# A change to a kernel

A Trainium2 kernel in Tile. Each change is traced through the code before it is run; then its result is given, and at the end why.

## The inputs

From the reference program:

~~~python
D_MODEL = 1024
BATCH = 1
SEQ = 2048
DEPTH = 1
CHUNK = 64
N_PREV_CHUNKS = 8
BAND = N_PREV_CHUNKS + 1
D_MIX = D_MODEL
HEAD_DIM = 64
ATTN_WIDTH = D_MIX // 2
N_ATTN_HEADS = ATTN_WIDTH // HEAD_DIM
CONV_WIDTH = D_MIX // 4
CONV_K = 3
POOL_WIDTH = D_MIX - ATTN_WIDTH - CONV_WIDTH
POOL_WINDOWS = (2, 4, 8, 16)
N_POOL_GROUPS = len(POOL_WINDOWS)
POOL_GROUP = POOL_WIDTH // N_POOL_GROUPS
REL_CLIP = 128
D_IN = 3 * ATTN_WIDTH + 3 * CONV_WIDTH + POOL_WIDTH
D_FF = 4 * D_MODEL
EPS = 1e-6
NEG_INF = -1e30
kernel_name = "hybrid_chunked_attn_conv_pool_trunk"
_drawn_inputs = setup_inputs
def setup_inputs(seed: int = 0) -> dict:
    key = jax.random.key(seed)
    ks = jax.random.split(key, 13)
    f32 = jnp.float32
    L = DEPTH
    x = jax.random.normal(ks[0], (BATCH, SEQ, D_MODEL), f32)
    norm1_g = 1.0 + 0.05 * jax.random.normal(ks[1], (L, D_MODEL), f32)
    w_in = jax.random.normal(ks[2], (L, D_MODEL, D_IN), f32) * D_MODEL ** -0.5
    q_norm_g = 1.0 + 0.05 * jax.random.normal(ks[3], (L, HEAD_DIM), f32)
    k_norm_g = 1.0 + 0.05 * jax.random.normal(ks[4], (L, HEAD_DIM), f32)
    rel_bias = 0.1 * jax.random.normal(ks[5], (L, N_ATTN_HEADS, 2 * REL_CLIP + 1), f32)
    conv_w = jax.random.normal(ks[6], (L, CONV_K, CONV_WIDTH), f32) * CONV_K ** -0.5
    pool_w = jax.random.normal(ks[7], (L, N_POOL_GROUPS, POOL_GROUP, POOL_GROUP), f32) * POOL_GROUP ** -0.5
    pool_scale = 0.5 + 0.1 * jax.random.normal(ks[8], (L, POOL_WIDTH), f32)
    w_out = jax.random.normal(ks[9], (L, D_MIX, D_MODEL), f32) * D_MIX ** -0.5
    norm2_g = 1.0 + 0.05 * jax.random.normal(ks[10], (L, D_MODEL), f32)
    w_mlp1 = jax.random.normal(ks[11], (L, D_MODEL, D_FF), f32) * D_MODEL ** -0.5
    w_mlp2 = jax.random.normal(ks[12], (L, D_FF, D_MODEL), f32) * D_FF ** -0.5
    return {"x": x, "norm1_g": norm1_g, "w_in": w_in, "q_norm_g": q_norm_g,
            "k_norm_g": k_norm_g, "rel_bias": rel_bias, "conv_w": conv_w,
            "pool_w": pool_w, "pool_scale": pool_scale, "w_out": w_out,
            "norm2_g": norm2_g, "w_mlp1": w_mlp1, "w_mlp2": w_mlp2}
def setup_inputs(seed=0):
    import zlib
    import numpy as np
    out = dict(_drawn_inputs(seed))
    spreads = {}
    factors = {'q_norm_g': 8.0, 'k_norm_g': 8.0, 'rel_bias': 8.0}
    for name, (base, spread) in spreads.items():
        noise = np.random.default_rng([zlib.crc32(name.encode()), seed]).standard_normal(out[name].shape)
        drawn = base * np.exp(spread * noise) if base else spread * noise
        out[name] = __import__('jax').numpy.asarray(drawn.astype(out[name].dtype))
    for name, factor in factors.items():
        out[name] = (out[name] * factor).astype(out[name].dtype)
    return out
~~~

## The kernel

This version passes the check below.

~~~python
from contextlib import ExitStack
import concourse.bass as bass
import concourse.tile as tile
from concourse import mybir
from concourse.masks import make_identity
from concourse._compat import with_exitstack
F32 = mybir.dt.float32
F32R = mybir.dt.float32r
F16 = mybir.dt.float16
BF16 = mybir.dt.bfloat16
AF = mybir.ActivationFunctionType
ALU = mybir.AluOpType
AX = mybir.AxisListType
PSUM = bass.MemoryType.PSUM
DRAM = bass.MemoryType.DRAM
P = 128
D = 1024
S = 2048
H = 8
HD = 64
FF = 4096
EPS = 1e-6
NEG = -1e30
TB = 512
NB = S // TB
NT = TB // P
KT = D // P
TM = 1024
PSC = 16384.0
WOPS, RAWS, TMPS = 12, 7, 7
C_G1, C_G2, C_QG, C_KG, C_CW, C_PS, C_FB = 0, 8, 16, 17, 18, 24, 26
NCOL = 34
AHEAD = 1500
WIN = (2, 4, 8, 16)
def weave(tc, main, side):
    n = 0
    while True:
        with tc.high_priority(offset=AHEAD):
            if next(main, StopIteration) is StopIteration:
                break
        for _ in range(3 if n == 0 else n % 2):
            next(side, None)
        n += 1
    for _ in side:
        pass
@with_exitstack
def trunk(ctx, tc, xT, cols, cinv, w_qkv, w_cp, w_out, w1, w2, nbias, pool_w, outT):
    nc = tc.nc
    sc, ve, te, gp, sy = nc.scalar, nc.vector, nc.tensor, nc.gpsimd, nc.sync
    const = ctx.enter_context(tc.tile_pool(name="const", bufs=1))
    dram = ctx.enter_context(tc.tile_pool(name="dram", bufs=1, space=DRAM))
    sm = ctx.enter_context(tc.tile_pool(name="sm", bufs=2))
    low, high = ExitStack(), ExitStack()
    psd = low.enter_context(tc.tile_pool(name="psd", bufs=2, space=PSUM))
    psa = high.enter_context(tc.tile_pool(name="psa", bufs=1, space=PSUM, side="right"))
    wraw = low.enter_context(tc.tile_pool(name="wraw", bufs=3))
    wsp = low.enter_context(tc.tile_pool(name="wsp", bufs=5))
    po = low.enter_context(tc.tile_pool(name="po", bufs=1))
    p1 = high.enter_context(tc.tile_pool(name="p1", bufs=1, side="right"))
    scr = high.enter_context(tc.tile_pool(name="scr", bufs=3, side="right"))
    hd = high.enter_context(tc.tile_pool(name="hd", bufs=2, side="right"))
    def pd(name, tag="d"):
        if tag == "d":
            return psd.tile([P, 512], F32, tag="d", name=name)
        return psa.tile([P, 512], F32, tag=tag, bufs=2, name=name)
    def pbig(name, tag):
        return psa.tile([P, 2, 512], F32, tag=tag, bufs=1, name=name)
    ident = const.tile([P, P], F32, name="ident")
    make_identity(nc, ident)
    col = const.tile([P, NCOL], F32, name="col")
    sy.dma_start(col, cols)
    cin = const.tile([P, 2, 16], F32, name="cin")
    sy.dma_start(cin, cinv)
    ones = const.tile([P, 1], F32, name="ones")
    ve.memset(ones, 1.0)
    ones16 = const.tile([P, 1], BF16, name="ones16")
    ve.memset(ones16, 1.0)
    qgs = const.tile([P, 1], F32, name="qgs")
    ve.scalar_tensor_tensor(out=qgs, in0=col[:, C_QG : C_QG + 1], scalar=0.125, in1=col[:, C_KG : C_KG + 1], op0=ALU.mult, op1=ALU.mult)
    x2d = dram.tile([KT, P, S], F32, name="x2d")
    r2d = dram.tile([NB, P, TB], F32, name="r2d")
    bd = dram.tile([H, P, 640], F32, name="bd")
    kd = dram.tile([H, P, S], F32, name="kd")
    vd = dram.tile([2, H, P, NT * 3 * HD], BF16, name="vd")
    def load_w(src, name, shape):
        raw = wraw.tile([P, 512], F32, tag="raw", name="r" + name)
        sy.dma_start(raw, src)
        w = wsp.tile([P, 2, 512], F32R, tag="w", name=name)
        sc.copy(w[:, 0], raw)
        ve.tensor_tensor(out=w[:, 1], in0=raw, in1=w[:, 0].bitcast(F32), op=ALU.subtract)
        return w.rearrange("p s (a b) -> p s a b", a=shape)
    def mm3(out, ah, al, bh, bl, start, stop):
        te.matmul(out, ah, bh, start=start, stop=False)
        te.matmul(out, ah, bl, start=False, stop=False)
        te.matmul(out, al, bh, start=False, stop=stop)
    def rsqrt(pool, a, n, tag):
        s = pool.tile([P, n], F32, tag=tag + "s", name=tag + "s")
        sc.activation(s, a, AF.Sqrt)
        r = pool.tile([P, n], F32, tag=tag + "r", name=tag + "r")
        ve.reciprocal(r, s)
        t = pool.tile([P, n], F32, tag=tag + "t", name=tag + "t")
        ve.tensor_tensor(out=t, in0=r, in1=r, op=ALU.mult)
        ve.tensor_tensor(out=t, in0=t, in1=a, op=ALU.mult)
        ve.tensor_scalar(t, t, -0.5, 1.5, op0=ALU.mult, op1=ALU.add)
        ve.tensor_tensor(out=r, in0=r, in1=t, op=ALU.mult)
        return r
    def scratch(name):
        return scr.tile([P, 512], F32, tag="s", name=name)
    pw = p1.tile([P, 2, 2, P], F32R, name="pw")
    pwr = scratch("pwr")
    sy.dma_start(pwr[:, :256], pool_w)
    pwv = pwr[:, :256].rearrange("p (j n) -> p j n", j=2)
    sc.copy(pw[:, 0], pwv)
    ve.tensor_tensor(out=pw[:, 1], in0=pwv, in1=pw[:, 0].bitcast(F32), op=ALU.subtract)
    z = p1.tile([P, 2, 2 + TB], F32, name="z")
    uh = p1.tile([P, 2, 16 + TB], F32, name="uh")
    ve.memset(z[:, :, 0:2], 0.0)
    ve.memset(uh[:, :, 0:16], 0.0)
    def bias_tables():
        for h in range(H):
            t = hd.tile([P, 640], F32, tag="bias", bufs=2, name=f"bi{h}")
            ve.memset(t[:, :384], 0.0)
            ve.memset(t[64:128, 0:64], NEG)
            nb = scratch(f"nb{h}")
            sy.dma_start(nb[:, :256], nbias[h])
            ve.tensor_scalar(t[:, 384:640], nb[:, :256], col[:, C_FB + h : C_FB + h + 1], None, op0=ALU.subtract)
            ve.memset(t[0:64, 576:640], NEG)
            sy.dma_start(bd[h], t)
    def sumsq(acc, src, first, pool):
        if first:
            sc.activation(acc, src, AF.Square)
        else:
            q = pool.tile([P, TB + 16], F32, tag="win", bufs=2, name="sq")[:, :TB] if pool is scr else pool.tile([P, 512], F32, tag="sq", bufs=1, name="sq")
            sc.activation(q, src, AF.Square)
            gp.tensor_tensor(out=acc, in0=acc, in1=q, op=ALU.add)
    def token_cols(acc, name):
        t = pd(name)
        for i in range(NT):
            te.matmul(t[:, i : i + 1], acc[:, i * P : (i + 1) * P], ones, start=True, stop=True)
        c = sm.tile([P, NT], F32, tag="ms", name=name + "c")
        ve.tensor_scalar(c, t[:, :NT], 1.0 / D, EPS, op0=ALU.mult, op1=ALU.add)
        return c
    def row_bcast(cs, name):
        t = pd(name)
        for i in range(NT):
            te.matmul(t[:, i * P : (i + 1) * P], cs[:, i : i + 1].broadcast_to([P, P]), ident, start=True, stop=True)
        return t
    cn = const.tile([P, FF // P], F32, name="cn")
    sq2 = const.tile([P, 64], F32, name="sq2")
    def survey():
        def norms(ft, sqs):
            t = pd(f"cn{ft}")
            for half in range(2):
                for kk in range(4):
                    te.matmul(t[:, 0:1], sqs[half][:, kk], ones16, start=half + kk == 0, stop=half == 1 and kk == 3)
            ve.tensor_copy(cn[:, ft : ft + 1], t[:, 0:1])
        last = None
        for ft in range(FF // P):
            sqs = []
            for half in range(2):
                raw = scr.tile([P, 512], F32, tag="x", bufs=3, name=f"pr{ft}_{half}")
                sy.dma_start(raw, w1[ft, half])
                q = scr.tile([P, 4, P], BF16, tag="pq", bufs=4, name=f"pq{ft}_{half}")
                sc.activation(q.rearrange("p a b -> p (a b)"), raw, AF.Square)
                sqs.append(q)
            if last:
                norms(*last)
            last = (ft, sqs)
            yield
        norms(*last)
        for i in range(64):
            raw = scr.tile([P, 512], F32, tag="x", bufs=3, name=f"ps{i}")
            sy.dma_start(raw, w2[i // 16, (i // 2) % 8, i % 2])
            q = scr.tile([P, 512], BF16, tag="pq", bufs=4, name=f"pt{i}")
            sc.activation(q, raw, AF.Square, accum_out=sq2[:, i : i + 1])
            if i % 2:
                yield
    surveyed = survey()
    g2s = const.tile([P, KT], F32, name="g2s")
    sw = const.tile([P, 2], F32, name="sw")
    beta = const.tile([P, 1], F32, name="beta")
    def scales():
        for _ in surveyed:
            pass
        m = const.tile([P, 4], F32, name="m")
        gg = const.tile([P, KT], F32, name="gg")
        ve.tensor_reduce(out=m[:, 0:1], in_=cn, axis=AX.X, op=ALU.max)
        ve.tensor_tensor(out=gg, in0=col[:, C_G2 : C_G2 + KT], in1=col[:, C_G2 : C_G2 + KT], op=ALU.mult)
        ve.tensor_reduce(out=m[:, 1:2], in_=gg, axis=AX.X, op=ALU.max)
        ve.tensor_reduce(out=m[:, 2:3], in_=sq2, axis=AX.X, op=ALU.max)
        for i in range(3):
            t = pd(f"mx{i}")
            te.matmul(t[:, :P], m[:, i : i + 1].broadcast_to([P, P]), ident, start=True, stop=True)
            ve.tensor_reduce(out=m[:, i : i + 1], in_=t[:, :P], axis=AX.X, op=ALU.max)
        ve.tensor_scalar(m[:, 0:3], m[:, 0:3], 1.05, 1e-30, op0=ALU.mult, op1=ALU.max)
        p = const.tile([P, 3], F32, name="p")
        sc.activation(p, m[:, 0:3], AF.Sqrt)
        big = const.tile([P, 3], F32, name="big")
        ve.tensor_scalar(big, p, 16777216.0, None, op0=ALU.mult)
        ve.tensor_tensor(out=p, in0=big, in1=p, op=ALU.add)
        ve.tensor_tensor(out=p, in0=p, in1=big, op=ALU.subtract)
        ve.reciprocal(big, p)
        ve.tensor_scalar(sw[:, 0:1], big[:, 0:1], 8192.0, None, op0=ALU.mult)
        ve.tensor_scalar(sw[:, 1:2], big[:, 2:3], 8192.0, None, op0=ALU.mult)
        ve.tensor_scalar(g2s, col[:, C_G2 : C_G2 + KT], big[:, 1:2], 256.0, op0=ALU.mult, op1=ALU.mult)
        ve.tensor_tensor(out=m[:, 3:4], in0=p[:, 0:1], in1=p[:, 1:2], op=ALU.mult)
        ve.tensor_tensor(out=m[:, 3:4], in0=m[:, 3:4], in1=m[:, 3:4], op=ALU.mult)
        ve.tensor_scalar(m[:, 3:4], m[:, 3:4], 2.0**-17, None, op0=ALU.mult)
        ve.tensor_tensor(out=beta, in0=m[:, 3:4], in1=p[:, 2:3], op=ALU.mult)
    def block(b, prev_out):
        t0 = b * TB
        xgs = [p1.tile([P, 2, TB], F32R, tag="xg", bufs=KT, name=f"xg{b}_{k}") for k in range(KT)]
        acc = p1.tile([P, TB], F32, tag="acc", name=f"acc{b}")
        def load_x(k):
            xr = scr.tile([P, 512], F32, tag="x", bufs=3, name=f"x{b}_{k}")
            sy.dma_start(xr, xT[k * P : (k + 1) * P, t0 : t0 + TB])
            g = col[:, C_G1 + k : C_G1 + k + 1]
            xg = xgs[k]
            sc.activation(xg[:, 0], xr, AF.Copy, scale=g)
            ve.scalar_tensor_tensor(out=xg[:, 1], in0=xr, scalar=g, in1=xg[:, 0].bitcast(F32), op0=ALU.mult, op1=ALU.subtract)
            sumsq(acc, xr, k == 0, scr)
        nrm = {}
        v = p1.tile([P, H, NT, 3, HD], BF16, tag="v", name=f"v{b}")
        def project(c):
            if c != 1:
                bigs = [pbig(f"a{b}_{c}_{i}", "st"[i]) for i in range(2)]
                ac = [bigs[i // 2][:, i % 2] for i in range(4)]
            else:
                ac = [pd(f"a{b}_{c}_{i}", "ad"[i % 2]) for i in range(4)]
            for k in range(KT):
                if c == 0:
                    load_x(k)
                w = load_w(w_qkv[c, k], f"wq{b}_{c}_{k}", 1)
                for i in range(NT):
                    mm3(ac[i], xgs[k][:, 0, i * P : (i + 1) * P], xgs[k][:, 1, i * P : (i + 1) * P], w[:, 0, 0], w[:, 1, 0], k == 0, k == KT - 1)
            return ac
        acq = project(0)
        ms1 = token_cols(acc, f"ms1_{b}")
        rstd = rsqrt(sm, ms1, NT, "r1")
        epsq = sm.tile([P, NT], F32, tag="epsq", name=f"epsq{b}")
        ve.tensor_scalar(epsq, ms1, EPS, None, op0=ALU.mult)
        def normalize(ac, nm):
            ss = sm.tile([P, NT, H], F32, tag="ss", name=f"ss{nm}{b}")
            for i in range(NT):
                q = scratch(f"sq{nm}{b}_{i}")
                sc.activation(q, ac[i], AF.Square)
                ve.tensor_reduce(out=ss[:, i], in_=q.rearrange("p (h d) -> p h d", h=H), axis=AX.X, op=ALU.add)
                ve.tensor_scalar(ss[:, i], ss[:, i], 1.0 / HD, epsq[:, i : i + 1], op0=ALU.mult, op1=ALU.add)
            f = rsqrt(sm, ss.rearrange("p t h -> p (t h)"), NT * H, "rq")
            o = p1.tile([P, NT, TB], F32, tag="n" + nm, name=f"n{nm}{b}")
            for i in range(NT):
                ve.tensor_tensor(
                    out=o[:, i].rearrange("p (h d) -> p h d", h=H),
                    in0=ac[i].rearrange("p (h d) -> p h d", h=H),
                    in1=f[:, i * H : (i + 1) * H].unsqueeze(2).broadcast_to([P, H, HD]),
                    op=ALU.mult,
                )
            return o
        if b == 0:
            bias_tables()
        ack = project(1)
        nrm["q"] = normalize(acq, "q")
        acv = project(2)
        nrm["k"] = normalize(ack, "k")
        R = p1.tile([P, TB], F32, tag="acc", name=f"R{b}")
        for i in range(NT):
            tv = scratch(f"tv{b}_{i}")
            sc.activation(tv, acv[i], AF.Copy, scale=rstd[:, i : i + 1])
            tvh = tv.rearrange("p (h d) -> p h d", h=H)
            ve.tensor_copy(v[:, :, i, 0], tvh)
            ve.tensor_tensor(out=tvh, in0=tvh, in1=v[:, :, i, 0], op=ALU.subtract)
            ve.tensor_copy(v[:, :, i, 1], tvh)
            ve.tensor_tensor(out=v[:, :, i, 2], in0=tvh, in1=v[:, :, i, 1], op=ALU.subtract)
        if b < NB - 1:
            for h in range(H):
                sy.dma_start(vd[b % 2, h], v[:, h].rearrange("p t s d -> p (t s d)"))
        rb = row_bcast(rstd, f"rb{b}")
        sc.copy(R, rb)
        mix = po.tile([P, 2, KT, TB], F32R, tag="mix", name=f"mix{b}")
        def prep(hp):
            nat = {}
            for nm in "kq":
                tp = pd(f"t{nm}{b}_{hp}", "a")
                for i in range(NT):
                    te.transpose(tp[:, i * P : (i + 1) * P], nrm[nm][:, i, hp * P : (hp + 1) * P], ident)
                hi = hd.tile([P, TB], F32R, tag=nm + "hi", bufs=2 if nm == "q" else 1, name=f"{nm}hi{b}_{hp}")
                lo = hd.tile([P, TB], F32R, tag=nm + "lo", bufs=1, name=f"{nm}lo{b}_{hp}")
                if nm == "k":
                    sc.copy(hi, tp)
                    ve.tensor_tensor(out=lo, in0=tp, in1=hi.bitcast(F32), op=ALU.subtract)
                else:
                    sc.activation(hi, tp, AF.Copy, scale=qgs)
                    ve.scalar_tensor_tensor(out=lo, in0=tp, scalar=qgs, in1=hi.bitcast(F32), op0=ALU.mult, op1=ALU.subtract)
                nat[nm] = (hi, lo)
            res = []
            for j in range(2):
                h = 2 * hp + j
                rows = slice(64 * j, 64 * j + 64)
                orow = slice(64 - 64 * j, 128 - 64 * j)
                for part, r in ((0, rows), (1, orow)):
                    sy.dma_start(kd[h, r, t0 : t0 + TB], nat["k"][part][rows].bitcast(F32))
                kx = hd.tile([P, 2 * TB], F32R, tag="kx", bufs=2, name=f"kx{b}_{h}")
                first = 0 if b else TB
                sy.dma_start(kx[:, first:].bitcast(F32), kd[h, :, t0 - TB + first : t0 + TB])
                qs = hd.tile([P, TB], F32R, tag="qs", bufs=2, name=f"qs{b}_{h}")
                for part, r in ((1, rows), (0, orow)):
                    sy.dma_start(qs[r].bitcast(F32), nat["q"][part][rows].bitcast(F32))
                vp = None
                if b:
                    vp = hd.tile([P, NT, 3, HD], BF16, tag="vp", bufs=2, name=f"vp{b}_{h}")
                    sy.dma_start(vp.rearrange("p t s d -> p (t s d)"), vd[(b - 1) % 2, h])
                bi = hd.tile([P, 640], F32, tag="bias", bufs=2, name=f"b{b}_{h}")
                sy.dma_start(bi, bd[h])
                res.append((kx, qs, nat["q"][0][rows], rows, vp, bi))
            return res
        def scores(u, st):
            hp, j, i = u
            h = 2 * hp + j
            kx, qs, qh, rows, vp, bi = st["heads"][j]
            lo_t = max(0, 4 * b + i - 4) - (4 * b - 4)
            nk = (4 + i + 1 - lo_t) * P
            hk = nk // 2
            c0 = lo_t * P
            s = pbig(f"s{b}_{h}_{i}", "s")
            for e in range(2):
                ks = slice(c0 + e * hk, c0 + (e + 1) * hk)
                te.matmul(s[:, e, :hk], qs[:, i * P : (i + 1) * P], kx[:, ks], start=True, stop=False)
                te.matmul(s[:, e, :hk], qh[:, i * P : (i + 1) * P], kx[rows, ks], start=False, stop=True)
            sb = hd.tile([P, 640], F32, tag="sb", bufs=2, name=f"sb{b}_{h}_{i}")
            nmx = sm.tile([P, 1], F32, tag="nmx", bufs=4, name=f"nm{b}_{h}_{i}")
            ve.tensor_tensor_reduce(
                out=sb[:, :nk].rearrange("p (e k) -> p e k", e=2),
                in0=s[:, :, :hk],
                in1=bi[:, 640 - nk :].rearrange("p (e k) -> p e k", e=2),
                scale=-1.0, scalar=3.0e38, op0=ALU.add, op1=ALU.min, accum_out=nmx,
            )
            sc.activation(sb[:, :nk], sb[:, :nk], AF.Exp, bias=nmx, scale=-1.0, accum_out=st["l"][:, i, j : j + 1])
            return sb, lo_t, nk, vp
        def values(u, st, sb, lo_t, nk, vp):
            hp, j, i = u
            h = 2 * hp + j
            pt = pbig(f"pt{b}_{h}_{i}", "t").rearrange("p a b -> p (a b)")
            nkt = nk // P
            for m in range(nkt):
                te.transpose(pt[:, m * P : (m + 1) * P], sb[:, m * P : (m + 1) * P], ident)
            pp = hd.tile([P, 2, 640], F16, tag="pp", name=f"pp{b}_{h}_{i}")
            sc.activation(pp[:, 0, :nk], pt[:, :nk], AF.Copy, scale=PSC)
            ve.scalar_tensor_tensor(out=pp[:, 1, :nk], in0=pt[:, :nk], scalar=PSC, in1=pp[:, 0, :nk], op0=ALU.mult, op1=ALU.subtract)
            for m in range(nkt):
                a = lo_t + m
                vv = vp[:, a] if a < 4 else v[:, h, a - 4]
                ms_ = slice(m * P, (m + 1) * P)
                for r, (pi, vi) in enumerate(((0, 0), (0, 1), (0, 2), (1, 0), (1, 1))):
                    te.matmul(st["y"][:, i, j], pp[:, pi, ms_], vv[:, vi], start=(m == 0 and r == 0), stop=(m == nkt - 1 and r == 4))
            if j == 1 and i == NT - 1:
                rl = sm.tile([P, NT, 2], F32, tag="rl", name=f"rl{b}_{hp}")
                ve.reciprocal(rl, st["l"])
                ve.tensor_scalar(rl, rl, 1.0 / PSC, None, op0=ALU.mult)
                yn = hd.tile([P, NT, 2, HD], F32, tag="yn", bufs=1, name=f"yn{b}_{hp}")
                ve.tensor_tensor(out=yn, in0=st["y"], in1=rl.unsqueeze(3).broadcast_to([P, NT, 2, HD]), op=ALU.mult)
                yt = pd(f"yt{b}_{hp}", "a")
                for i in range(NT):
                    te.transpose(yt[:, i * P : (i + 1) * P], yn[:, i].rearrange("p h d -> p (h d)"), ident)
                sc.copy(mix[:, 0, hp], yt)
                ve.tensor_tensor(out=mix[:, 1, hp], in0=yt, in1=mix[:, 0, hp].bitcast(F32), op=ALU.subtract)
        def attention():
            ready = prep(0)
            yield
            pending = None
            for hp in range(H // 2):
                st = {"heads": ready}
                st["l"] = sm.tile([P, NT, 2], F32, tag="l", name=f"l{b}_{hp}")
                for j in range(2):
                    if j == 1 and hp < H // 2 - 1:
                        ready = prep(hp + 1)
                        yield
                    for i in range(NT):
                        u = (hp, j, i)
                        got = scores(u, st)
                        if pending:
                            values(*pending)
                        if j == 0 and i == 0:
                            st["y"] = pd(f"y{b}_{hp}", "a").rearrange("p (t h d) -> p t h d", t=NT, h=2)
                        pending = (u, st, *got)
                        yield
            values(*pending)
            yield
        def dense(g):
            t = pd(f"cp{b}_{g}")
            for half in range(2):
                w = load_w(w_cp[g, half], f"wc{b}_{g}_{half}", 4)
                for kk in range(4):
                    k = half * 4 + kk
                    mm3(t, w[:, 0, kk], w[:, 1, kk], xgs[k][:, 0], xgs[k][:, 1], k == 0, k == KT - 1)
            return t
        def split(e, src):
            sc.copy(mix[:, 0, e], src)
            ve.tensor_tensor(out=mix[:, 1, e], in0=src, in1=mix[:, 0, e].bitcast(F32), op=ALU.subtract)
        def convpool():
            def windows(j):
                n = TB + 16
                u = uh[:, j]
                sums = []
                prev, w, lo = u, 1, 0
                levels = 2 * j + 2
                for lev in range(levels):
                    o = scr.tile([P, n], F32, tag="win", bufs=2, name=f"w{b}_{j}_{lev}")
                    lo += w
                    r = slice(64, 128) if lev == levels - 1 else slice(0, 128)
                    gp.tensor_tensor(out=o[r, lo:], in0=prev[r, lo:], in1=prev[r, lo - w : n - w], op=ALU.add)
                    sums.append(o)
                    prev, w = o, 2 * w
                mh = scr.tile([P, 2, TB], F32R, tag="mh", bufs=1, name=f"mh{b}_{j}")
                m = scratch(f"m{b}_{j}")
                for half in range(2):
                    r = slice(64 * half, 64 * half + 64)
                    ws = sums[levels - 2 + half]
                    ve.scalar_tensor_tensor(out=m[r], in0=ws[r, 16:], scalar=1.0 / WIN[2 * j + half], in1=u[r, 16:], op0=ALU.mult, op1=ALU.subtract)
                    if b == 0:
                        ve.tensor_tensor(out=m[r, 0:16], in0=ws[r, 16:32], in1=cin[r, j], op=ALU.mult)
                        ve.tensor_tensor(out=m[r, 0:16], in0=m[r, 0:16], in1=u[r, 16:32], op=ALU.subtract)
                sc.copy(mh[:, 0], m)
                ve.tensor_tensor(out=mh[:, 1], in0=m, in1=mh[:, 0].bitcast(F32), op=ALU.subtract)
                return mh
            def mapped(j, mh):
                t = pd(f"pl{b}_{j}")
                mm3(t, pw[:, 0, j], pw[:, 1, j], mh[:, 0], mh[:, 1], True, True)
                g = col[:, C_PS + j : C_PS + j + 1]
                sc.activation(mix[:, 0, 6 + j], t, AF.Copy, scale=g)
                ve.scalar_tensor_tensor(out=mix[:, 1, 6 + j], in0=t, scalar=g, in1=mix[:, 0, 6 + j].bitcast(F32), op0=ALU.mult, op1=ALU.subtract)
            def conv():
                for j in range(2):
                    t = dense(3 * j)
                    hs = scratch(f"hs{b}_{j}")
                    ve.tensor_tensor(out=hs, in0=t, in1=R, op=ALU.mult)
                    yield
                    t = dense(3 * j + 1)
                    gs = scratch(f"gs{b}_{j}")
                    ve.tensor_tensor(out=gs, in0=t, in1=R, op=ALU.mult)
                    if b:
                        ve.tensor_copy(z[:, j, 0:2], z[:, j, TB : TB + 2])
                    ve.tensor_tensor(out=z[:, j, 2:], in0=hs, in1=gs, op=ALU.mult)
                    yy = scratch(f"yc{b}_{j}")
                    cw = [col[:, C_CW + 2 * i + j : C_CW + 2 * i + j + 1] for i in range(3)]
                    sc.activation(yy, z[:, j, 0:TB], AF.Copy, scale=cw[0])
                    ve.scalar_tensor_tensor(out=yy, in0=z[:, j, 1 : TB + 1], scalar=cw[1], in1=yy, op0=ALU.mult, op1=ALU.add)
                    ve.scalar_tensor_tensor(out=yy, in0=z[:, j, 2 : TB + 2], scalar=cw[2], in1=yy, op0=ALU.mult, op1=ALU.add)
                    yield
                    t = dense(3 * j + 2)
                    gb = scratch(f"gb{b}_{j}")
                    ve.tensor_tensor(out=gb, in0=t, in1=R, op=ALU.mult)
                    ve.tensor_tensor(out=yy, in0=yy, in1=gb, op=ALU.mult)
                    split(4 + j, yy)
                    yield
            for j in range(2):
                t = dense(6 + j)
                if b:
                    ve.tensor_copy(uh[:, j, 0:16], uh[:, j, TB : TB + 16])
                ve.tensor_tensor(out=uh[:, j, 16:], in0=t, in1=R, op=ALU.mult)
                yield
            steps = conv()
            for j in range(2):
                mh = windows(j)
                next(steps)
                yield
                next(steps)
                yield
                mapped(j, mh)
            yield from steps
        acc2 = po.tile([P, TB], F32, tag="acc2", name=f"acc2{b}")
        def outproj():
            for d in range(KT):
                t = pd(f"o{b}_{d}")
                xr = po.tile([P, 512], F32, tag="xo", bufs=2, name=f"xo{b}_{d}")
                sy.dma_start(xr, xT[d * P : (d + 1) * P, t0 : t0 + TB])
                for half in (1, 0):
                    w = load_w(w_out[d, half], f"wo{b}_{d}_{half}", 4)
                    for kk in range(4):
                        k = half * 4 + kk
                        mm3(t, w[:, 0, kk], w[:, 1, kk], mix[:, 0, k], mix[:, 1, k], half == 1 and kk == 0, half == 0 and kk == 3)
                ve.tensor_tensor(out=xr, in0=xr, in1=t, op=ALU.add)
                sy.dma_start(x2d[d, :, t0 : t0 + TB], xr)
                sumsq(acc2, xr, d == 0, po)
                yield
        def stats():
            ms2 = token_cols(acc2, f"ms2_{b}")
            r2 = rsqrt(sm, ms2, NT, "r1")
            rb2 = row_bcast(r2, f"rb2{b}")
            r2s = po.tile([P, 512], F32, tag="sq", bufs=1, name=f"r2s{b}")
            sc.copy(r2s, rb2)
            sy.dma_start(r2d[b], r2s)
        def pace(steps):
            for n, _ in enumerate(steps):
                next(surveyed, None)
                if n % 8 == 0:
                    next(surveyed, None)
                yield
        def side():
            yield from prev_out[0]
            c = convpool()
            for _ in range(2):
                next(c)
                yield
            prev_out[1]()
            yield from c
        weave(tc, attention(), pace(side()))
        return outproj(), stats
    prev_out = (iter(()), lambda: None)
    for b in range(NB):
        prev_out = block(b, prev_out)
    scales()
    high.close()
    pm0 = ctx.enter_context(tc.tile_pool(name="pm0", bufs=2, space=PSUM, side="right"))
    xp = ctx.enter_context(tc.tile_pool(name="xp", bufs=28, side="right"))
    wp = ctx.enter_context(tc.tile_pool(name="wp", bufs=WOPS, side="right"))
    rp = ctx.enter_context(tc.tile_pool(name="rp", bufs=RAWS, side="right"))
    sp = ctx.enter_context(tc.tile_pool(name="sp", bufs=TMPS, side="right"))
    def tmp(name):
        return sp.tile([P, 512], F32, tag="t", name=name)
    def split16(src, pool, tag, name, scale=None):
        t = pool.tile([P, 2, 512], F16, tag=tag, name=name)
        if scale is None:
            sc.copy(t[:, 0], src)
            ve.tensor_tensor(out=t[:, 1], in0=src, in1=t[:, 0], op=ALU.subtract)
        else:
            sc.activation(t[:, 0], src, AF.Copy, scale=scale)
            ve.scalar_tensor_tensor(out=t[:, 1], in0=src, scalar=scale, in1=t[:, 0], op0=ALU.mult, op1=ALU.subtract)
        return t
    def weight_sums(srcs, scale, nm):
        raws = []
        for i, src in enumerate(srcs):
            t = rp.tile([P, 512], F32, tag="r", name=f"r{i}_{nm}")
            sy.dma_start(t, src)
            raws.append(t)
        a11, a12, a21, a22 = raws
        s1 = rp.tile([P, 512], F32, tag="r", name=f"s1_{nm}")
        mk = lambda src, op: split16(src, wp, "w", f"{op}_{nm}", scale)
        o = {}
        gp.tensor_tensor(out=s1, in0=a21, in1=a22, op=ALU.add)
        o["a11"] = mk(a11, "a11")
        gp.tensor_tensor(out=a21, in0=a11, in1=a21, op=ALU.subtract)
        o["a12"] = mk(a12, "a12")
        o["s1"] = mk(s1, "s1")
        gp.tensor_tensor(out=s1, in0=s1, in1=a11, op=ALU.subtract)
        o["a22"] = mk(a22, "a22")
        o["s3"] = mk(a21, "s3")
        gp.tensor_tensor(out=a12, in0=a12, in1=s1, op=ALU.subtract)
        o["s2"] = mk(s1, "s2")
        o["s4"] = mk(a12, "s4")
        return o
    def data_sums(b11, b12, b21, b22, mk, nm):
        o = {}
        o["b11"] = mk(b11, "b11")
        t1 = tmp("t1" + nm)
        gp.tensor_tensor(out=t1, in0=b12, in1=b11, op=ALU.subtract)
        gp.tensor_tensor(out=b12, in0=b22, in1=b12, op=ALU.subtract)
        o["b21"] = mk(b21, "b21")
        o["b22"] = mk(b22, "b22")
        gp.tensor_tensor(out=b22, in0=b22, in1=t1, op=ALU.subtract)
        o["t1"] = mk(t1, "t1")
        o["t3"] = mk(b12, "t3")
        gp.tensor_tensor(out=b21, in0=b21, in1=b22, op=ALU.subtract)
        o["t2"] = mk(b22, "t2")
        o["t4"] = mk(b21, "t4")
        return o
    def product(bank, w, xs, start):
        n = len(xs)
        for q in range(n):
            for i, (a, c) in enumerate(((0, 0), (0, 1), (1, 0))):
                te.matmul(bank, w[:, a, q * P : (q + 1) * P], xs[q][:, c], start=start and q == 0 and i == 0, stop=q == n - 1 and i == 2, skip_group_check=not start)
    xd = dram.tile([4, 7, P, 1024], F16, name="xd")
    OPS = ("b11", "t2", "t3", "t1", "b21", "t4", "b22")
    def prepare(tb, k, mk):
        rr = []
        for n in range(2):
            t = tmp(f"rr{tb}_{k}_{n}")
            sy.dma_start(t, r2d[2 * tb + n])
            rr.append(t)
        q = []
        for kk in (k, k + 4):
            for n in range(2):
                t0 = tb * TM + n * 512
                t = rp.tile([P, 512], F32, tag="r", name=f"x2_{tb}_{kk}_{n}")
                sy.dma_start(t, x2d[kk, :, t0 : t0 + 512])
                ve.scalar_tensor_tensor(out=t, in0=t, scalar=g2s[:, kk : kk + 1], in1=rr[n], op0=ALU.mult, op1=ALU.mult)
                q.append(t)
        return data_sums(*q, mk, f"x{tb}_{k}")
    def prepare_direct(tb):
        out = []
        for k in range(4):
            out.append(prepare(tb, k, lambda src, op: split16(src, xp, "x", f"x{op}_{tb}_{k}")))
            yield out
    def prepare_spill(tb, k):
        def mk(src, op):
            t = split16(src, wp, "w", f"y{op}_{tb}_{k}")
            sy.dma_start(xd[k, OPS.index(op)], t.rearrange("p a b -> p (a b)"))
        prepare(tb, k, mk)
    def reload(tb):
        out = [{} for _ in range(4)]
        for i, op in enumerate(OPS):
            for k in range(4):
                t = xp.tile([P, 2, 512], F16, tag="x", name=f"z{op}_{tb}_{k}")
                sy.dma_start(t.rearrange("p a b -> p (a b)"), xd[k, i])
                out[k][op] = t
        return out
    NC = 4
    NU = FF // 256 // NC
    def load(u):
        kind, tb, c, i = u
        nm = f"{kind}{tb}_{c}_{i}"
        if kind == "u":
            ft = 2 * (NU * c + i)
            return weight_sums([w1[ft, 0], w1[ft, 1], w1[ft + 1, 0], w1[ft + 1, 1]], sw[:, 0:1], nm)
        return weight_sums([w2[c, i, 0], w2[c, i, 1], w2[c, i + 4, 0], w2[c, i + 4, 1]], sw[:, 1:2], nm)
    units = [(kind, tb, c, i) for tb in range(S // TM) for c in range(NC) for kind in "ud" for i in range(4)]
    xin = prepare_direct(0)
    nxt = load(units[0])
    for n, _ in enumerate(prev_out[0]):
        if n % 2 == 1:
            X = next(xin)
    prev_out[1]()
    low.close()
    pm1 = ctx.enter_context(tc.tile_pool(name="pm1", bufs=2, space=PSUM))
    ap = ctx.enter_context(tc.tile_pool(name="ap", bufs=1))
    fp = ctx.enter_context(tc.tile_pool(name="fp", bufs=28))
    def bank(i, nm):
        return (pm1 if i == 3 else pm0).tile([P, 512], F32, tag=f"b{i}", name=f"b{i}_{nm}")
    def up(u, w, X):
        nm = "_".join(map(str, u))
        b = [bank(i, nm) for i in range(4)]
        xs = lambda op: [X[k][op] for k in range(4)]
        product(b[0], w["a11"], xs("b11"), True)
        u2 = tmp("u2" + nm)
        sc.copy(u2, b[0])
        product(b[1], w["s2"], xs("t2"), True)
        ve.tensor_tensor(out=u2, in0=b[1], in1=u2, op=ALU.add)
        product(b[2], w["s3"], xs("t3"), True)
        u3 = tmp("u3" + nm)
        ve.tensor_tensor(out=u3, in0=b[2], in1=u2, op=ALU.add)
        product(b[3], w["s1"], xs("t1"), True)
        ve.tensor_tensor(out=u3, in0=b[3], in1=u3, op=ALU.add)
        product(b[0], w["a12"], xs("b21"), False)
        product(b[2], w["a22"], xs("t4"), False)
        c21 = tmp("c21" + nm)
        ve.tensor_tensor(out=c21, in0=b[2], in1=u2, op=ALU.add)
        product(b[3], w["s4"], xs("b22"), False)
        ve.tensor_tensor(out=u2, in0=b[3], in1=u2, op=ALU.add)
        c11 = tmp("c11" + nm)
        for src, dst in ((b[0], c11), (u3, u3), (c21, c21), (u2, u2)):
            sc.activation(dst, src, AF.Relu, scale=2.0**-19)
            sc.activation(dst, dst, AF.Square)
        return data_sums(c11, u2, c21, u3, lambda src, op: split16(src, fp, "f", f"f{op}_{nm}"), nm)
    def down(u, w, F, acc):
        _, tb, c, dp = u
        nm = "_".join(map(str, u))
        b = [bank(i, nm) for i in range(4)]
        xs = lambda op: [f[op] for f in F]
        c11, u2, a22, a21, a12 = [acc[:, i, dp] for i in range(5)]
        def add(a, bk, fresh=False):
            if fresh and c == 0:
                sc.copy(a, bk)
            else:
                ve.tensor_tensor(out=a, in0=a, in1=bk, op=ALU.add)
        product(b[0], w["a11"], xs("b11"), True)
        add(u2, b[0], True)
        product(b[1], w["s2"], xs("t2"), True)
        add(u2, b[1])
        product(b[2], w["s3"], xs("t3"), True)
        add(a22, b[2], True)
        product(b[3], w["s1"], xs("t1"), True)
        add(a22, b[3])
        product(b[0], w["a12"], xs("b21"), False)
        add(c11, b[0], True)
        product(b[2], w["a22"], xs("t4"), False)
        add(a21, b[2], True)
        product(b[3], w["s4"], xs("b22"), False)
        add(a12, b[3], True)
        if c == NC - 1:
            for a in (a22, a21, a12):
                gp.tensor_tensor(out=a, in0=a, in1=u2, op=ALU.add)
            for a, dh, n in ((c11, 0, 0), (a22, 1, 1), (a21, 1, 0), (a12, 0, 1)):
                d, t0 = dp + 4 * dh, tb * TM + n * 512
                x = tmp(f"xe{nm}_{dh}_{n}")
                sy.dma_start(x, x2d[d, :, t0 : t0 + 512])
                ve.scalar_tensor_tensor(out=x, in0=a, scalar=beta, in1=x, op0=ALU.mult, op1=ALU.add)
                sy.dma_start(outT[d * P : (d + 1) * P, t0 : t0 + 512], x)
    for n, u in enumerate(units):
        kind, tb, c, i = u
        w = nxt
        if n + 1 < len(units):
            nxt = load(units[n + 1])
        if kind == "u":
            if i == 0:
                F = []
                if c == 0:
                    acc = ap.tile([P, 5, 4, 512], F32, tag="acc", name=f"acc{tb}")
            F.append(up(u, w, X))
            if c == NC - 1 and i == 3 and tb == 0:
                Xn = reload(1)
        else:
            down(u, w, F, acc)
            if tb == 0 and c == 1:
                prepare_spill(1, i)
            if c == NC - 1 and i == 3 and tb == 0:
                X = Xn
def kernel(**inputs):
    import numpy as np
    import concourse.bacc as bacc
    from concourse.bass_utils import run_bass_kernel_spmd
    a = {k: np.asarray(v) for k, v in inputs.items()}
    f32 = np.float32
    w_in = a["w_in"][0]
    o = 1536
    cg = lambda base, j: w_in[:, base + 128 * j : base + 128 * (j + 1)]
    groups = []
    for j in range(2):
        groups += [cg(o + 512, j), cg(o + 256, j), cg(o, j)]
    groups += [cg(o + 768, j) for j in range(2)]
    def pack_cols(w, ncol):
        k, n = w.shape
        return np.ascontiguousarray(w.reshape(k // 512, 4, 128, n // 128, 128).transpose(3, 0, 2, 1, 4)).reshape(n // 128, k // 512, 128, 512)
    w_cp = np.stack([pack_cols(np.ascontiguousarray(g), 1)[0] for g in groups])
    w_qkv = np.ascontiguousarray(w_in[:, :1536].reshape(8, 128, 3, 512).transpose(2, 0, 1, 3))
    w_out = pack_cols(a["w_out"][0], 1)
    w1 = pack_cols(a["w_mlp1"][0], 1)
    w2 = np.ascontiguousarray(a["w_mlp2"][0].reshape(4, 4, 2, 128, 8, 128).transpose(0, 4, 2, 3, 1, 5)).reshape(4, 8, 2, 128, 512)
    cols = np.zeros((128, NCOL), f32)
    cols[:, C_G1 : C_G1 + 8] = a["norm1_g"][0].reshape(8, 128).T
    cols[:, C_G2 : C_G2 + 8] = a["norm2_g"][0].reshape(8, 128).T
    cols[:, C_QG] = np.tile(a["q_norm_g"][0], 2)
    cols[:, C_KG] = np.tile(a["k_norm_g"][0], 2)
    for i in range(3):
        for j in range(2):
            cols[:, C_CW + 2 * i + j] = a["conv_w"][0, i, 128 * j : 128 * (j + 1)]
    for j in range(2):
        cols[:, C_PS + j] = a["pool_scale"][0, 128 * j : 128 * (j + 1)]
    rb = a["rel_bias"][0]
    for h in range(H):
        cols[:, C_FB + h] = rb[h, 256]
    dist = np.arange(128)[:, None] + 128 - np.arange(256)[None, :]
    nbias = np.ascontiguousarray(rb[:, np.clip(dist, -128, 128) + 128])
    pw = np.zeros((128, 2, 128), f32)
    for g in range(4):
        r = slice(64 * (g % 2), 64 * (g % 2) + 64)
        pw[r, g // 2, r] = a["pool_w"][0, g]
    cinv = np.zeros((128, 2, 16), f32)
    for g in range(4):
        cinv[64 * (g % 2) : 64 * (g % 2) + 64, g // 2] = f32(1) / np.minimum(np.arange(16) + 1, WIN[g]).astype(f32)
    arrays = {
        "xT": np.ascontiguousarray(a["x"][0].T),
        "cols": cols,
        "cinv": cinv,
        "w_qkv": w_qkv,
        "w_cp": w_cp,
        "w_out": w_out,
        "w1": w1,
        "w2": w2,
        "nbias": nbias,
        "pool_w": pw.reshape(128, 256),
    }
    nc = bacc.Bacc("TRN2", target_bir_lowering=False, num_devices=1)
    args = {n: nc.dram_tensor(n, v.shape, mybir.dt.from_np(v.dtype), kind="ExternalInput").ap() for n, v in arrays.items()}
    args["outT"] = nc.dram_tensor("outT", (D, S), F32, kind="ExternalOutput").ap()
    with tile.TileContext(nc, schedule_with_timeline_sim=True) as tc:
        trunk(tc, **args)
    r = run_bass_kernel_spmd(nc, [arrays], core_ids=[0])
    return np.ascontiguousarray(r.results[0]["outT"].T)[None]
~~~

## The check

Each version is built for the chip and then run in the instruction-level simulator with its race detector on. The run must end, and the outputs must be finite and agree with the reference within bounds. A version can fail by a data race, a semaphore race, a deadlock, NaN or inf, wrong values, a read of memory that it has not written, or a refusal by the build. The simulator fills memory that was never written with NaN and refuses most reads of bytes that still belong to an earlier tile. Tile gives a tile its slot at its first write; tiles of one tag take their slots in the order in which the code first writes them, while other ready work may be reordered; a deadlock over slots is found when the kernel is built. The race detector takes semaphore waits and drains, with what follows from them, as order. Queue order serves between TensorE's matmuls and transposes, except in the row-tile case below; on another engine it does not order a compute instruction's write after an earlier compute instruction's read, whatever the distance. It also counts as data races, when nothing orders them, two engines on one PSUM bank and 32-partition quadrant, reads included; two matmuls from different row tiles of one tiling mode into one bank and quadrant; and two Pool instructions in which different Q7 cores both read or both write the same 16 partitions, the cores being counted from each operand's start partition. A wait on an engine's compute instruction covers its earlier compute instructions. Most reads of SBUF or PSUM bytes last written under another tensor's name are refused, padding included.

## Change 1, to the kernel above

~~~diff
--- before.py
+++ after.py
@@ -30,19 +30,28 @@
 WOPS, RAWS, TMPS = 12, 7, 7
 C_G1, C_G2, C_QG, C_KG, C_CW, C_PS, C_FB = 0, 8, 16, 17, 18, 24, 26
 NCOL = 34
-AHEAD = 1500
 WIN = (2, 4, 8, 16)
-def weave(tc, main, side):
-    n = 0
-    while True:
-        with tc.high_priority(offset=AHEAD):
-            if next(main, StopIteration) is StopIteration:
-                break
-        for _ in range(3 if n == 0 else n % 2):
+class InOrder:
+    def __init__(self, tc):
+        self.tc, self.last = tc, None
+        self.seen = len(tc.nc.cur_bb.bb.instructions)
+    def mark(self):
+        new = self.tc.nc.cur_bb.bb.instructions[self.seen :]
+        self.seen += len(new)
+        for ins in new:
+            if ins.engine == self.tc.nc.tensor.engine:
+                if self.last is not None:
+                    self.tc.add_manual_dep(ins, self.last, mybir.DependencyInfo(mybir.DependencyClass.NoSync, mybir.DependencyReason.DATA), reason="order")
+                self.last = ins.name
+def weave(tc, main, side, share):
+    order = InOrder(tc)
+    for n in main:
+        order.mark()
+        for _ in range(n * share):
             next(side, None)
-        n += 1
+            order.mark()
     for _ in side:
-        pass
+        order.mark()
 @with_exitstack
 def trunk(ctx, tc, xT, cols, cinv, w_qkv, w_cp, w_out, w1, w2, nbias, pool_w, outT):
     nc = tc.nc
@@ -336,16 +345,21 @@
             )
             sc.activation(sb[:, :nk], sb[:, :nk], AF.Exp, bias=nmx, scale=-1.0, accum_out=st["l"][:, i, j : j + 1])
             return sb, lo_t, nk, vp
-        def values(u, st, sb, lo_t, nk, vp):
+        def flip(u, st, sb, lo_t, nk, vp):
             hp, j, i = u
             h = 2 * hp + j
             pt = pbig(f"pt{b}_{h}_{i}", "t").rearrange("p a b -> p (a b)")
-            nkt = nk // P
-            for m in range(nkt):
+            for m in range(nk // P):
                 te.transpose(pt[:, m * P : (m + 1) * P], sb[:, m * P : (m + 1) * P], ident)
             pp = hd.tile([P, 2, 640], F16, tag="pp", name=f"pp{b}_{h}_{i}")
             sc.activation(pp[:, 0, :nk], pt[:, :nk], AF.Copy, scale=PSC)
             ve.scalar_tensor_tensor(out=pp[:, 1, :nk], in0=pt[:, :nk], scalar=PSC, in1=pp[:, 0, :nk], op0=ALU.mult, op1=ALU.subtract)
+            return u, st, pp, lo_t, nk // P, vp
+        def values(u, st, pp, lo_t, nkt, vp):
+            hp, j, i = u
+            h = 2 * hp + j
+            if j == 0 and i == 0:
+                st["y"] = pd(f"y{b}_{hp}", "a").rearrange("p (t h d) -> p t h d", t=NT, h=2)
             for m in range(nkt):
                 a = lo_t + m
                 vv = vp[:, a] if a < 4 else v[:, h, a - 4]
@@ -358,33 +372,40 @@
                 ve.tensor_scalar(rl, rl, 1.0 / PSC, None, op0=ALU.mult)
                 yn = hd.tile([P, NT, 2, HD], F32, tag="yn", bufs=1, name=f"yn{b}_{hp}")
                 ve.tensor_tensor(out=yn, in0=st["y"], in1=rl.unsqueeze(3).broadcast_to([P, NT, 2, HD]), op=ALU.mult)
-                yt = pd(f"yt{b}_{hp}", "a")
-                for i in range(NT):
-                    te.transpose(yt[:, i * P : (i + 1) * P], yn[:, i].rearrange("p h d -> p (h d)"), ident)
-                sc.copy(mix[:, 0, hp], yt)
-                ve.tensor_tensor(out=mix[:, 1, hp], in0=yt, in1=mix[:, 0, hp].bitcast(F32), op=ALU.subtract)
+                return hp, yn
+        def finish(hp, yn):
+            yt = pd(f"yt{b}_{hp}", "a")
+            for i in range(NT):
+                te.transpose(yt[:, i * P : (i + 1) * P], yn[:, i].rearrange("p h d -> p (h d)"), ident)
+            sc.copy(mix[:, 0, hp], yt)
+            ve.tensor_tensor(out=mix[:, 1, hp], in0=yt, in1=mix[:, 0, hp].bitcast(F32), op=ALU.subtract)
         def attention():
             ready = prep(0)
-            yield
-            pending = None
-            for hp in range(H // 2):
-                st = {"heads": ready}
-                st["l"] = sm.tile([P, NT, 2], F32, tag="l", name=f"l{b}_{hp}")
-                for j in range(2):
-                    if j == 1 and hp < H // 2 - 1:
-                        ready = prep(hp + 1)
-                        yield
-                    for i in range(NT):
-                        u = (hp, j, i)
-                        got = scores(u, st)
-                        if pending:
-                            values(*pending)
-                        if j == 0 and i == 0:
-                            st["y"] = pd(f"y{b}_{hp}", "a").rearrange("p (t h d) -> p t h d", t=NT, h=2)
-                        pending = (u, st, *got)
-                        yield
-            values(*pending)
-            yield
+            yield 2
+            scored = flipped = done = None
+            units = [(hp, j, i) for hp in range(H // 2) for j in range(2) for i in range(NT)]
+            for u in units + [None, None]:
+                if u:
+                    hp, j, i = u
+                    if j == 0 and i == 0:
+                        st = {"heads": ready}
+                        st["l"] = sm.tile([P, NT, 2], F32, tag="l", name=f"l{b}_{hp}")
+                    got = (u, st, *scores(u, st))
+                else:
+                    got = None
+                yield 1
+                if done:
+                    finish(*done)
+                if flipped:
+                    done = values(*flipped)
+                flipped = flip(*scored) if scored else None
+                scored = got
+                yield 1
+                if u and j == 0 and i == NT - 1 and hp < H // 2 - 1:
+                    ready = prep(hp + 1)
+                    yield 0
+            finish(*done)
+            yield 0
         def dense(g):
             t = pd(f"cp{b}_{g}")
             for half in range(2):
@@ -392,6 +413,8 @@
                 for kk in range(4):
                     k = half * 4 + kk
                     mm3(t, w[:, 0, kk], w[:, 1, kk], xgs[k][:, 0], xgs[k][:, 1], k == 0, k == KT - 1)
+                    if kk % 2 and k < KT - 1:
+                        yield
             return t
         def split(e, src):
             sc.copy(mix[:, 0, e], src)
@@ -430,11 +453,11 @@
                 ve.scalar_tensor_tensor(out=mix[:, 1, 6 + j], in0=t, scalar=g, in1=mix[:, 0, 6 + j].bitcast(F32), op0=ALU.mult, op1=ALU.subtract)
             def conv():
                 for j in range(2):
-                    t = dense(3 * j)
+                    t = yield from dense(3 * j)
                     hs = scratch(f"hs{b}_{j}")
                     ve.tensor_tensor(out=hs, in0=t, in1=R, op=ALU.mult)
                     yield
-                    t = dense(3 * j + 1)
+                    t = yield from dense(3 * j + 1)
                     gs = scratch(f"gs{b}_{j}")
                     ve.tensor_tensor(out=gs, in0=t, in1=R, op=ALU.mult)
                     if b:
@@ -446,14 +469,14 @@
                     ve.scalar_tensor_tensor(out=yy, in0=z[:, j, 1 : TB + 1], scalar=cw[1], in1=yy, op0=ALU.mult, op1=ALU.add)
                     ve.scalar_tensor_tensor(out=yy, in0=z[:, j, 2 : TB + 2], scalar=cw[2], in1=yy, op0=ALU.mult, op1=ALU.add)
                     yield
-                    t = dense(3 * j + 2)
+                    t = yield from dense(3 * j + 2)
                     gb = scratch(f"gb{b}_{j}")
                     ve.tensor_tensor(out=gb, in0=t, in1=R, op=ALU.mult)
                     ve.tensor_tensor(out=yy, in0=yy, in1=gb, op=ALU.mult)
                     split(4 + j, yy)
                     yield
             for j in range(2):
-                t = dense(6 + j)
+                t = yield from dense(6 + j)
                 if b:
                     ve.tensor_copy(uh[:, j, 0:16], uh[:, j, TB : TB + 16])
                 ve.tensor_tensor(out=uh[:, j, 16:], in0=t, in1=R, op=ALU.mult)
@@ -461,10 +484,9 @@
             steps = conv()
             for j in range(2):
                 mh = windows(j)
-                next(steps)
-                yield
-                next(steps)
-                yield
+                for _ in range(8):
+                    next(steps)
+                    yield
                 mapped(j, mh)
             yield from steps
         acc2 = po.tile([P, TB], F32, tag="acc2", name=f"acc2{b}")
@@ -478,6 +500,8 @@
                     for kk in range(4):
                         k = half * 4 + kk
                         mm3(t, w[:, 0, kk], w[:, 1, kk], mix[:, 0, k], mix[:, 1, k], half == 1 and kk == 0, half == 0 and kk == 3)
+                        if kk == 1 or (kk == 3 and half == 1):
+                            yield
                 ve.tensor_tensor(out=xr, in0=xr, in1=t, op=ALU.add)
                 sy.dma_start(x2d[d, :, t0 : t0 + TB], xr)
                 sumsq(acc2, xr, d == 0, po)
@@ -491,19 +515,18 @@
             sy.dma_start(r2d[b], r2s)
         def pace(steps):
             for n, _ in enumerate(steps):
-                next(surveyed, None)
-                if n % 8 == 0:
+                if n % 4 == 0 or n % 32 == 1:
                     next(surveyed, None)
                 yield
         def side():
             yield from prev_out[0]
             c = convpool()
-            for _ in range(2):
+            for _ in range(8):
                 next(c)
                 yield
             prev_out[1]()
             yield from c
-        weave(tc, attention(), pace(side()))
+        weave(tc, attention(), pace(side()), 1)
         return outproj(), stats
     prev_out = (iter(()), lambda: None)
     for b in range(NB):
@@ -616,7 +639,7 @@
     xin = prepare_direct(0)
     nxt = load(units[0])
     for n, _ in enumerate(prev_out[0]):
-        if n % 2 == 1:
+        if n % 8 == 7:
             X = next(xin)
     prev_out[1]()
     low.close()
~~~

### Trace

1. The hunks, in the diff's order:
- `AHEAD` and `high_priority` go. `InOrder.mark` adds a NoSync edge from each new TensorE instruction to the previous one. `weave` runs `n * share` side steps per main yield.
- `values` is cut into `flip` (PSUM tag "t", tag "pp"), `values` (tag "a", `st["y"]`, tags "rl", "yn") and `finish` (tag "a", `yt`, writes `mix[:, 0, hp]` and `mix[:, 1, hp]`).
- `attention` becomes a three-stage pipeline with yields of 2, 1, 1 and 0.
- `dense` and `outproj` yield inside a PSUM group of tag "d". `conv`, `convpool`, `side` and `pace` get new step counts, and the `prepare_direct` loop uses `n % 8 == 7`.

2. Tuples first. `scores` returns `sb, lo_t, nk, vp`, so `scored` is `(u, st, sb, lo_t, nk, vp)`, which fits `flip`. `flip` returns `u, st, pp, lo_t, nk // P, vp`, which fits `values`. There are 34 iterations (32 units and two `None`). Iteration 9 runs `values` on unit 7 and sets `done = (0, yn)`. Iteration 10 calls `finish(0, yn)`, then `values` on unit 8 resets `done` to None. Iteration 33 runs `values` on unit 31, and the trailing `finish(*done)` serves hp 3. No unit is lost.

3. Tags "sb" and "pp", two slots each. In iteration n, `scores` writes sb(n) and `flip` then reads sb(n-1). When sb(n+1) is written, sb(n-1) has been read earlier in the code. `values` reads pp(n-2) before `flip` writes pp(n-1). Neither needs a third slot.

4. Can a group left open in `dense` be disturbed? The yields fall at k = 1, 3 and 5, with another after the group. Meanwhile `norms` may take the other "d" slot, and `tensor_copy` frees it. Two live tiles sit in two banks, and the Trainium skill's PSUM page limits a `first_mm` clear to the bank it writes. `dense` takes 4 steps, so 8 `next(c)` end both pool groups before `stats`, and 8 `next(steps)` end two conv groups before `mapped`. No third "d" tile is live.

5. What does the edge chain do? `add_manual_dep(ins, self.last, ...)` makes each TensorE instruction traced inside one `weave` follow the one traced before it, main and side together. Code order is now compulsory for that engine. In the passing code TensorE work from the side could overtake blocked main work; here it cannot. A slot is therefore safe only if no TensorE instruction that must run before its release stands later in the chain than one that needs the slot.

6. The prefetch tags under that test. `prep(hp + 1)` comes after unit (hp, 0, 3). kx, qs and bias have two slots; those of head 2hp+2 take head 2hp's. Those of head 2hp+3 wait for the scores of (hp, 1, 3), later in the chain. Their first writes are DMAs, and the TensorE work in between does not read them. vp of head 2hp+2 waits likewise for `values` of (hp, 0, 3), with its first reader after that. These waits do not close a cycle.

7. Tag "mix": `mix = po.tile([P, 2, KT, TB], F32R, tag="mix", ...)` in a pool of `bufs=1`. In block b the side starts with `yield from prev_out[0]`, the outproj of block b-1, which reads mix of b-1. The first write of mix of block b, `sc.copy(mix[:, 0, hp], yt)` in `finish(0)`, must wait until all eight d of that outproj have run. How many steps does it take? For each d: half 1 yields at kk = 1 and kk = 3, half 0 yields at kk = 1, and one yield follows the sums. That is 4 per d and 32 in all; the last read of mix of b-1 falls in step 32. `pace` passes steps one for one.

8. Counting side steps in block 1. `prep(0)` yields 2, giving 2 steps. Each iteration yields 1 and 1, and each `prep` afterwards yields 0. Iterations 0 to 9 bring the count to 22. Iteration 10 adds 1 after its scores, making 23 before `finish(0)`. Outproj has done d = 0 to 4 and three quarters of d = 5. The `sc.copy` into mix of block 1 cannot have a slot yet.

9. Is that a mere wait or a block? Tag "a" has two slots (`bufs=2` in `pd`). At iteration 10 `finish(0)` writes yt of hp 0 into one. Then `values` on unit 8 writes y of hp 1 into the other, the one that y of hp 0 left after `yn`. Iteration 10's second yield makes 24 steps, and iteration 11 makes 26. Unit 11 is (1, 0, 3), so `prep(2)` follows, and its first TensorE instruction is the transpose into `tp = pd(f"t{nm}{b}_{hp}", "a")` for "k". It needs an "a" slot.

10. Who can free one? y of hp 1 stays live until `values` on unit 15, at iteration 17, later in the chain. yt of hp 0 is freed only after `sc.copy(mix[:, 0, hp], yt)` and the following subtract, which need the mix slot. That slot is freed by outproj steps 27 to 32: half 0 of d = 6 and all of d = 7, matmuls on `mix[:, 0, k]` of block 0. In the chain these matmuls stand behind the transpose of `prep(2)`. The cycle is: transpose waits for yt, yt for mix, mix for the outproj matmuls, and these for the transpose through the "order" edge.

11. Does any edge of the cycle give way? Block 0 has `iter(())` for outproj and escapes. In block 1 the counts are fixed by the generators: 26 against 32, on every schedule. No other engine can free the slot, since y and yt are the only holders.

12. The last hunk: outproj of block 3 gives n = 0 to 31, so `n % 8 == 7` fires at 7, 15, 23 and 31, four `next(xin)`. That agrees with the four k of `prepare_direct`.

13. Weighing: tuples, groups and the other tags close. The cycle over tags "a" and "mix" with the TensorE chain in block 1 is certain on every schedule, and a deadlock over slots is found at the build. The forecast is a deadlock.

Verdict before the run: it deadlocks (chance of passing: 5 in 100).

### Result

The version deadlocked.

~~~text
DeadlockException: Deadlock detected!
Tile vp1_4_3981 (needed by I-3982, InstDMACopy from kernel.py::320) is waiting for a slot of tag 'vp' of pool 'hd' (bufs=2); all of that tag's slots are held by vp1_2_3343, vp1_3_3354.
Tile mix1_2987 (needed by I-3827, InstTensorCopy from kernel.py::380) is waiting for a slot of tag 'mix' of pool 'po' (bufs=1); all of that tag's slots are held by mix0_784.
Tile b1_5_3994 (needed by I-3995, InstDMACopy from kernel.py::322) is waiting for a slot of tag 'bias' of pool 'hd' (bufs=2); all of that tag's slots are held by b1_3_3356, b1_4_3983.
Tile tk1_2_3956 (needed by I-3957, InstMatmult from kernel.py::294) is waiting for a slot of tag 'a' of pool 'psa' (bufs=2); all of that tag's slots are held by y1_1_3829, yt1_0_3822.
Tile pq18_0_4230 (needed by I-4231, InstActivation from kernel.py::173) is waiting for a slot of tag 'pq' of pool 'scr' (bufs=4); all of that tag's slots are held by pq16_0_3900, pq16_1_3904, pq17_0_4086, pq17_1_4090.
Tile pr19_1_4290 (needed by I-4291, InstDMACopy from kernel.py::171) is waiting for a slot of tag 'x' of pool 'scr' (bufs=3); all of that tag's slots are held by pr18_0_4228, pr18_1_4232, pr19_0_4286.
Tile xo1_0_6255 (needed by I-6256, InstDMACopy from kernel.py::497) is waiting for a slot of tag 'xo' of pool 'po' (bufs=2); all of that tag's slots are held by xo0_6_3885, xo0_7_4071.
Tile wc1_7_0_4379 (needed by I-4380, InstTensorCopy from kernel.py::98) is waiting for a slot of tag 'w' of pool 'wsp' (bufs=5); all of that tag's slots are held by wc1_6_0_4219, wc1_6_1_4316, wo0_6_0_4007, wo0_7_0_4153, wo0_7_1_4075.
Tile rwc1_0_1_4683 (needed by I-4684, InstDMACopy from kernel.py::96) is waiting for a slot of tag 'raw' of pool 'wraw' (bufs=3); all of that tag's slots are held by rwc1_0_0_4565, rwc1_7_0_4377, rwc1_7_1_4460.
If the tiles on a line above must be live at the same time, raise bufs= for their tag or give some of them another tag.
[cut]
~~~

## Trying a fix

Steps 7 to 10 found it. Slot "a": tk1_2 waits behind y1_1 and yt1_0; yt1_0 needs mix1, held by mix0; its last outproj readers are steps 27 to 32, behind 26. The repair traces those steps before prep(2).

~~~diff
--- before.py
+++ after.py
@@ -382,5 +382,5 @@
         def attention():
             ready = prep(0)
-            yield 2
+            yield 12
             scored = flipped = done = None
             units = [(hp, j, i) for hp in range(H // 2) for j in range(2) for i in range(NT)]
~~~

With 12 opening steps, block 1 reaches 12 + 20 + 1 = 33 before finish(0), so all 32 outproj steps stand earlier in the chain and mix0 can go before prep(2) needs slot "a". Blocks 2 and 3 count alike; no space is added. Convolution steps also come earlier, but R and xgs are already traced. A race hidden by the failed build is the main remaining risk. Chance of passing: 77 in 100.

The patched version passed the check.

The run confirms that the earlier outproj steps open the ring; it stopped nowhere else, though the patched version was not run on a chip. The patch cures the fault for the check. It gives up part of the even interleaving: ten more side steps stand in front of the first scores of every block, block 0 included. Opening with 8 would reach 32 before `prep(2)`, but was not run.

## Why change 1 failed

The rule: once the `InOrder` chain fixes TensorE order, a slot that a chained instruction needs must depend on no TensorE work traced after it. Here a one-slot tile that the side still reads blocks a main write, and that write holds a second slot that the chain needs next. Before the change no such edge tied the two streams, so side matmuls that were ready could pass a blocked transpose and release `mix`.

On a chip. The build stops while the instructions are being ordered, so no program exists and nothing reaches a chip.

The trace in hindsight. The ring is the true cause. Steps 7 to 10 decided it, and the numbers they count hold. The tiles `wo0_6_0`, `wo0_7_0` and `wo0_7_1`, which still hold 'w' slots, agree with step 10's remainder, half 0 of d = 6 and all of d = 7. Step 6's waits on vp and bias appear in the message, with the holders it expected; the patched version leaves those tags as they were and passes, so they closed no ring of their own. The first result could not show whether steps 3, 4 and 12 hold, since the build stopped; the passing run, which leaves their lines alone, agrees with them.

To carry over. When a change pins all TensorE work of two interleaved streams to code order, count the side steps made before each main-stream write that needs a slot the side still reads, and check whether the blocked write keeps a slot that chain entries ahead of the releasing side steps need.
